# A change to a kernel

A Trainium2 kernel in raw Bass. Each change is traced through the code before it is run; then its result is given, and at the end why.

## The inputs

From the reference program:

~~~python
D_MODEL = 1024
BATCH = 1
SEQ = 256
DEPTH = 2
HEAD_DIM = 64
HEADS_PER_GROUP = 4
GROUP_WIDTH = HEADS_PER_GROUP * HEAD_DIM
N_MIXERS = 4
D_MIX = N_MIXERS * GROUP_WIDTH
MLA_Q_RANK = 192
MLA_KV_RANK = 128
MLA_NOPE_DIM = HEAD_DIM
MLA_ROPE_DIM = 32
MLA_V_DIM = HEAD_DIM
ROPE_THETA = 10000.0
Q_BLOCK = 128
MOBA_BLOCK = 256
MOBA_TOPK = 3
MOBA_Q_CHUNK = 32
CONV_WIDTH = 31
NUM_BUCKETS = 32
MAX_DISTANCE = 1024
NORM_EPS = 1e-6
COLS_MLA = MLA_Q_RANK + MLA_KV_RANK + MLA_ROPE_DIM
COLS_SB = 3 * GROUP_WIDTH
COLS_MOBA = 3 * GROUP_WIDTH
COLS_CONV = 2 * GROUP_WIDTH
COLS_GATE = D_MIX
D_IN_PROJ = COLS_MLA + COLS_SB + COLS_MOBA + COLS_CONV + COLS_GATE
SPLITS = [COLS_MLA, COLS_MLA + COLS_SB, COLS_MLA + COLS_SB + COLS_MOBA,
          COLS_MLA + COLS_SB + COLS_MOBA + COLS_CONV]
CHUNK = 64
N_MIXERS_2 = 2
GLA_HEADS = 4
GLA_DK = D_MODEL // 2
GLA_DV = D_MODEL
GLA_DK_HEAD = GLA_DK // GLA_HEADS
GLA_DV_HEAD = GLA_DV // GLA_HEADS
GLA_GATE_RANK = 16
MAX_REL = 128
def setup_inputs(seed=0):
    out = dict(first_inputs(seed))
    for name, value in second_inputs(seed + 1).items():
        if name != "x":
            out[name + "_2"] = value
    return out
def setup_inputs(seed=0):
    import zlib
    import numpy as np
    out = dict(_drawn_inputs(seed))
    spreads = {}
    factors = {'mla_q_norm_g': 5.222,
     'mla_kv_norm_g': 2.984,
     'conv_ln_b': 3.386,
     'gla_b_gk_2': 7.111,
     'gla_g_norm_2': 23.59,
     'att_b_in_2': 7.52,
     'att_rel_bias_2': 5.903}
    for name, (base, spread) in spreads.items():
        noise = np.random.default_rng([zlib.crc32(name.encode()), seed]).standard_normal(out[name].shape)
        drawn = base * np.exp(spread * noise) if base else spread * noise
        out[name] = __import__('jax').numpy.asarray(drawn.astype(out[name].dtype))
    for name, factor in factors.items():
        out[name] = (out[name] * factor).astype(out[name].dtype)
    return out
~~~

## The kernel

This version passes the check below. Parts that the changes do not touch are left out, as marked.

~~~python
from contextlib import ExitStack
import math
import concourse.bass as bass
from concourse import mybir
import numpy as np
F32 = mybir.dt.float32
U32 = mybir.dt.uint32
I32 = mybir.dt.int32
ALU = mybir.AluOpType
ACT = mybir.ActivationFunctionType
P = 128
S = 256
NT = S // P
D = 1024
KC = D // P
# ... lines 16 to 29 left out
UNIT = 2048
SLOTS = 5
# ... lines 32 to 34 left out
T1 = U1 // SLOTS
# ... lines 36 to 55 left out
GROUPS = 16
# ... lines 57 to 60 left out
NG = 16 + AG
N_GLA = DEPTH * U1
N_FF0 = N_GLA + NG
N_ATT = N_FF0 + 2 * GROUPS + 15
N_FF1 = N_ATT + 16
SEVEN = GROUPS - 1
GW_AT = [w + w // 2 for w in range(16)]
GA_AT = [3 * a + 2 for a in range(AG - 1)] + [NG - 1]
ADA_1 = [N_GLA + n for n in GA_AT] + [N_FF0 + 3 + 3 * g for g in range(SEVEN - 1)] + [N_FF0 + 2 + 3 * (SEVEN - 1)]
# ... lines 70 to 72 left out
class Event:
    def __init__(self, sem, per):
        self.sem, self.per = sem, per
    def at(self, layer, k):
        return layer * self.per + k if self.per else k
class Chain:
    def __init__(self, eng, sem):
        self.eng, self.sem, self.base, self.n = eng, sem, 0, 0
    def enter(self, turn, per):
        self.start, self.per = self.base + self.n, per
        self.base, self.n = self.start + turn * per, 0
    def leave(self, turns):
        assert self.n == self.per, ("steps in the loop", self.n)
        self.base, self.n = self.start + turns * self.per, 0
    def do(self, ins):
        ins.then_inc(self.sem, 1)
        self.n += 1
# ... lines 90 to 92 left out
    def sync(self, back=0):
        self.eng.wait_ge(self.sem, self.base + self.n - back)
def build(nc, x, units, cols, small, post_g, consts, onehot, rel_bias, ccol, colb_in, ada_rows,
          ln_rows, low_in, gk_in, att_line, v_row, out):
    with ExitStack() as ctx:
# ... lines 98 to 101 left out
        def event(name, per):
            return Event(sem(name), per)
        bank = [ctx.enter_context(nc.psum_tensor(f"bank{i}", [P, 512], F32)) for i in range(8)]
        G, A = bank[:4], bank[4:]
# ... lines 106 to 111 left out
        raw = sb("raw", [P, SLOTS, UNIT])
        xt = sb("xt", [P, NT, D])
        xs = sb("xs", [P, NT, D])
        hT = sb("hT", [P, KC, S])
        gateT = sb("gateT", [P, KC, S])
        yT = sb("yT", [P, KC, S])
# ... lines 118 to 132 left out
        cact = sb("cact", [P, KC])
# ... lines 134 to 149 left out
        wlow = sb("wlow", [P, KC, 16])
        wgk = sb("wgk", [17, GLA])
        arena = sb("arena", [P, ARENA])
        def views(offset=0):
            at = [offset]
            def view(*dims):
                n = math.prod(dims)
# ... lines 157 to 193 left out
        shsc = view2(4 * KC)
        ucoef = view2(4, 2, KC)
        ytmp = view2(NT, D)
        stay = 3 * D + 2 * D + 4 * KC + 8 * KC + NT * D
# ... lines 198 to 201 left out
        cum = state[:, 2]
        epos, eneg, eend = view3(H, S), view3(H, S), view3(H, S)
        qf, qb, kf, kb, ke = (view3(H, S) for _ in range(5))
        ken = view3(NT, H, P)
        vg = yT.rearrange("p k s -> p (k s)").rearrange("p (t d) -> p t d", t=NT)
# ... lines 207 to 219 stand in the diff
        landed = [sem(f"landed{i}") for i in range(SLOTS)]
        used = [sem(f"used{i}") for i in range(SLOTS)]
        x_in, const_in, rel_in, relb_in, line_in, bias_ready, rr_out, y_out = (sem(n) for n in (
            "x_in", "const_in", "rel_in", "relb_in", "line_in", "bias_ready", "rr_out", "y_out"))
        layer_in = event("layer_in", 48)
        act_step, dve_step = sem("act_step"), sem("dve_step")
# ... lines 226 to 271 left out
        u_act, u_dve = event("u_act", 4), event("u_dve", 4)
        y_part = event("y_part", 3)
        xn_ready, xu_ready = event("xn_ready", 2), event("xu_ready", 1)
        lowp_ready, low_ready, lgp_ready, las_ready = (sem(n) for n in ("lowp_ready", "low_ready", "lgp_ready", "las_ready"))
        la_ready, cump_ready, cum_ready, decay_ready = (sem(n) for n in ("la_ready", "cump_ready", "cum_ready", "decay_ready"))
        qkm_ready, vg_ready, gate_ready = sem("qkm_ready"), sem("vg_ready"), sem("gate_ready")
        attp_ready, att_ready, kep_ready, ken_ready = (sem(n) for n in ("attp_ready", "att_ready", "kep_ready", "ken_ready"))
# ... lines 279 to 289 stand in the diff
        v4_ready, oq_ready = event("v4_ready", 2), event("oq_ready", 1)
        def wait_landed(eng, turns, n):
            eng.wait_ge(landed[n % SLOTS], 16 * (turns + n // SLOTS + 1))
        def wait_used(eng, turns, n):
            eng.wait_ge(used[n % SLOTS], turns + n // SLOTS + 1)
# ... lines 295 to 297 left out
        def _(sp):
# ... lines 299 to 302 left out
            for s in range(SLOTS):
                sp.dma_start(raw[:, s, :], units[s, :, :]).then_inc(landed[s], 16)
            with sp.Fori(1, N_UNITS // SLOTS) as i:
                for s in range(SLOTS):
                    sp.wait_ge(used[s], i)
                    sp.dma_start(raw[:, s, :], units[i * SLOTS + s, :, :]).then_inc(landed[s], 16)
# ... lines 309 to 312 left out
        def _(pool):
            pool.memset(zeros[:], 0.0).then_inc(zeros_ready, 1)
            pool.memset(relb[:], 1.0).then_inc(ones_ready, 1)
            def layer_vectors(l):
# ... lines 317 to 320 left out
                pool.dma_start(gb[:], post_g[l, :, :].to_broadcast([P, D])).then_inc(layer_in.sem, 16)
# ... lines 322 to 336 left out
            pool.dma_start(gate_row[:].rearrange("p r d -> p (r d)"), ada_rows[:, 0:3 * D].to_broadcast([P, 3 * D])).then_inc(row_in, 16)
            pool.dma_start(ln_row[:].rearrange("p g d -> p (g d)"), ln_rows[0, :, :].to_broadcast([P, 2 * D])).then_inc(lnrow_in, 16)
            pool.memset(low[0:32, :], 1.0).then_inc(low_ones, 1)
            pool.memset(att[:], 0.0).then_inc(att_zero, 1)
            def norm_rows(s):
                pool.wait_ge(xu_ready.sem, xu_ready.at(s - 1, 1))
                pool.dma_start(ln_row[:].rearrange("p g d -> p (g d)"), ln_rows[s, :, :].to_broadcast([P, 2 * D])).then_inc(lnrow_in, 16)
            norm_rows(1)
            pool.wait_ge(xn_ready.sem, xn_ready.at(0, 2))
            pool.dma_start(gate_row[:, 0, :], ada_rows[:, 3 * D:].to_broadcast([P, D])).then_inc(row_in, 16)
            pool.dma_start(vrow[:], v_row.to_broadcast([P, D])).then_inc(line2_in, 16)
# ... lines 348 to 370 left out
        def _(act):
# ... lines 372 to 379 left out
            def head_copy(h0, j, banks, again=False):
# ... lines 381 to 384 left out
                act.activation(probsT[:, b, :], banks[b][:, 0:384], ACT.Copy).then_inc(pt_ready.sem, 1)
# ... lines 386 to 389 left out
            with act.Fori(0, DEPTH) as l:
                ch.enter(l, ACT_STEPS)
                act.wait_ge(x_new.sem, x_new.at(l, 1))
                ch.do(act.activation(xs[:, 0, :], xt[:, 0, :], ACT.Square, accum_out=ss[:, 0:1]))
                act.wait_ge(x_new.sem, x_new.at(l, 2))
                act.activation(xs[:, 1, :], xt[:, 1, :], ACT.Square, accum_out=ss[:, 1:2]).then_inc(ss_ready.sem, 1)
                act.wait_ge(layer_in.sem, layer_in.at(l, 48))
                for q in range(2):
                    act.wait_ge(htp_ready.sem, htp_ready.at(l, q + 1))
                    for i in range(2):
                        c = 2 * q + i
                        act.activation(hT[:, c, :], G[q][:, i * S:(i + 1) * S], ACT.Copy,
                                       scale=col[:, C_PRE + c:C_PRE + c + 1]).then_inc(ht_act.sem, 1)
                wait_used(act, T1 * l, U_MLA1)
                for t in range(NT):
                    act.activation(mu[:, t, :], A[t][:, 0:MLA_IN], ACT.Copy).then_inc(mu_ready.sem, 1)
# ... lines 406 to 416 left out
                act.activation(qkB[:, 0], G[2][:], ACT.Copy, scale=HD_SCALE).then_inc(qk_ready.sem, 1)
                act.wait_ge(cnp_ready.sem, cnp_ready.at(l, 1))
                act.activation(cT[:, 0, :], A[2][:, 0:S], ACT.Copy, scale=col[:, C_QG:C_QG + 1]).then_inc(ct_ready.sem, 1)
                act.activation(cT[:, 2, :], A[2][:, S:2 * S], ACT.Copy, scale=col[:, C_KVG:C_KVG + 1]).then_inc(ct_ready.sem, 1)
                act.activation(cT[0:64, 1, :], A[3][0:64, 0:S], ACT.Copy,
                               scale=col[0:64, C_QG + 1:C_QG + 2]).then_inc(ct_ready.sem, 1)
                wait_used(act, T1 * l, U_BK)
                act.activation(qkB[:, 1], G[3][:], ACT.Copy).then_inc(qk_ready.sem, 1)
                act.wait_ge(up_ready.sem, up_ready.at(l, 1))
                for t in range(NT):
                    act.activation(qn[:, t].rearrange("p h d -> p (h d)"), A[t][:, 0:H * QD], ACT.Copy).then_inc(upc_ready.sem, 1)
                act.wait_ge(up_ready.sem, up_ready.at(l, 2))
                for t in range(NT):
                    kv = A[2 + t][:].rearrange("p (h d) -> p h d", h=H)
                    act.activation(kn[:, t, :, 0:HD], kv[:, :, 0:HD], ACT.Copy).then_inc(upc_ready.sem, 1)
                    act.activation(va[:, t], kv[:, :, HD:], ACT.Copy).then_inc(upc_ready.sem, 1)
                wait_used(act, T1 * l, U_V1)
                for t in range(NT):
                    act.activation(vBC[:, t, :], G[t][:], ACT.Copy).then_inc(v_ready.sem, 1)
# ... lines 436 to 444 left out
                act.activation(qkC[:, 0], G[0][:], ACT.Copy, scale=HD_SCALE).then_inc(qk_ready.sem, 1)
                wait_used(act, T1 * l, U_CK)
                act.activation(qkC[:, 1], G[1][:], ACT.Copy).then_inc(qk_ready.sem, 1)
                for i, (dst, h0, b) in enumerate(((qT, 0, A[2]), (qT, 2, A[3]), (kT, 0, A[1]), (kT, 2, A[2]))):
                    act.wait_ge(qkp_ready.sem, qkp_ready.at(l, i + 1))
                    act.activation(dst[0:QD, h0:h0 + 2, :], b[0:QD, :], ACT.Copy).then_inc(qkT_ready.sem, 1)
# ... lines 451 to 475 left out
                for i, u in enumerate((U_O2, U_O3)):
                    wait_used(act, T1 * l, u)
                    for t in range(NT):
                        last = act.activation(xs[:, t, i * 512:(i + 1) * 512], OB[i][t][:], ACT.Square,
# ... lines 480 to 484 left out
            def stage_input(s):
                act.wait_ge(coef_ready.sem, coef_ready.at(s // 2, 1))
                for q in range(2):
                    act.wait_ge(tp_ready.sem, tp_ready.at(s, q + 1))
                    for i in range(2):
# ... lines 490 to 508 stand in the diff
            act.activation(low[0:16, :], A[1][0:16, 0:S], ACT.Copy).then_inc(low_ready, 1)
            act.wait_ge(lgp_ready, 1)
            for t in range(NT):
                ch.do(act.activation(las[:, t, :], A[t][:], ACT.Abs))
# ... lines 513 to 517 left out
            for g in range(2):
                act.activation(cum[:, 2 * g:2 * g + 2, :], A[g][:], ACT.Copy).then_inc(cum_ready, 1)
# ... lines 520 to 527 left out
            for c in range(2):
                wait_used(act, 0, N_GLA + GW_AT[5 + 2 * c])
                for t in range(NT):
                    act.activation(vg[:, t, c * 512:(c + 1) * 512], A[(2 + t, t)[c]][:], ACT.Copy).then_inc(vg_ready, 1)
            def gates(g0):
                for g in (g0, g0 + 1):
                    wait_used(act, 0, N_GLA + GW_AT[8 + g])
                    act.activation(gateT[:, 2 * g:2 * g + 2, :], G[g][:], ACT.Silu).then_inc(gate_ready, 1)
            gates(0)
            act.wait_ge(kep_ready, 1)
            for t in range(NT):
                act.activation(ken[:, t].rearrange("p h d -> p (h d)"), G[2 + t][:], ACT.Copy).then_inc(ken_ready, 1)
            act.wait_ge(stp_ready, 1)
            for g in range(2):
                act.activation(state[:, 0, 2 * g:2 * g + 2, :], G[g][:], ACT.Copy).then_inc(st0_ready, 1)
# ... lines 543 to 574 left out
            relu_groups(N_FF1, 6)
        @block.vector
        def _(dve):
# ... lines 578 to 592 left out
            def ada_unit(l, a):
# ... lines 594 to 596 left out
                for i in range(2):
                    w = raw[:, n % SLOTS, i * D:(i + 1) * D]
# ... lines 599 to 608 left out
                    else:
                        ins.then_inc(used[n % SLOTS], 1)
# ... lines 611 to 661 left out
            with dve.Fori(0, DEPTH) as l:
# ... lines 663 to 666 left out
                for t in range(NT):
                    dve.tensor_scalar(xs[:, t, :], xt[:, t, :], rs[:, t:t + 1], None, ALU.mult).then_inc(xs_ready.sem, 1)
                dve.wait_ge(layer_in.sem, layer_in.at(l, 48))
                for q in range(2, 4):
                    dve.wait_ge(htp_ready.sem, htp_ready.at(l, q + 1))
                    for i in range(2):
                        c = 2 * q + i
                        dve.tensor_scalar(hT[:, c, :], G[q][:, i * S:(i + 1) * S],
# ... lines 675 to 686 left out
                for i, op in enumerate((ALU.subtract, ALU.add)):
                    dve.tensor_tensor(kn[:, :, :, HD + 16 * i:HD + 16 * (i + 1)],
                                      tmp[2 * i].unsqueeze(2).to_broadcast([P, NT, H, 16]),
                                      tmp[2 * i + 1].unsqueeze(2).to_broadcast([P, NT, H, 16]), op).then_inc(rope_ready.sem, 1)
# ... lines 691 to 704 left out
                cs = rope[:, :, 0, :].unsqueeze(2).to_broadcast([P, NT, H, 16])
                sn = rope[:, :, 1, :].unsqueeze(2).to_broadcast([P, NT, H, 16])
                tmp = rotate(qr, cs, sn, H)
                for i, op in enumerate((ALU.subtract, ALU.add)):
# ... lines 709 to 713 left out
                for b, c0, w in ZB:
                    c = slice(c0, c0 + w)
                    ch.do(dve.scalar_tensor_tensor(lbeta[:, c], b[:, 0:w], 0.0, spl[:, c], ALU.min, ALU.subtract))
                    ch.do(dve.scalar_tensor_tensor(nl[:, c], b[:, 0:w], 0.0, spl[:, c], ALU.max, ALU.add))
                ch.sync()
                for i in range(3):
# ... lines 720 to 722 left out
                    dve.tensor_tensor(v, v, keep.unsqueeze(1).to_broadcast([P, nh, P]), ALU.mult).then_inc(nl_ready.sem, 1)
# ... lines 724 to 731 left out
                def gate(g):
# ... lines 733 to 735 left out
                    if g < 3:
                        dve.scalar_tensor_tensor(gateT[:, c, :], th[:], 1.0, x, ALU.add, ALU.mult).then_inc(silu_ready.sem, 1)
                    else:
                        ch.do(dve.tensor_scalar(th[:], th[:], 0.5, 0.5, ALU.mult, ALU.add))
                        ch.sync()
                        dve.tensor_tensor(gateT[:, c, :], th[:], x, ALU.mult).then_inc(silu_ready.sem, 1)
                def gated(k, b):
                    dve.wait_ge(silu_ready.sem, silu_ready.at(l, k // 2 + 1))
                    dve.scalar_tensor_tensor(yT[:, k:k + 2, :], gateT[:, k:k + 2, :], 0.5,
# ... lines 745 to 753 left out
                for v in (v0, v1):
                    dve.tensor_tensor(v, v, keep.unsqueeze(1).to_broadcast([P, H, P]), ALU.mult).then_inc(at_ready.sem, 1)
                head_norm(8 * l, 1)
                for j in range(2 * H):
# ... lines 758 to 781 left out
                    if j == 3:
                        inv_root(4 * l + 3, 2)
                        for t in range(NT):
                            dve.tensor_scalar(cnat[:, t, :], G[2][:, t * GW:(t + 1) * GW], bag[:, t, 0:1],
                                              rs[:, t:t + 1], ALU.subtract, ALU.mult).then_inc(cnat_ready.sem, 1)
                dve.wait_ge(silu_ready.sem, silu_ready.at(l, 4))
                dve.wait_ge(cvp_ready.sem, cvp_ready.at(l, 3))
                for c in range(2):
                    dve.scalar_tensor_tensor(yT[:, 6 + c, :], G[2][:, c * S:(c + 1) * S],
                                             col[:, C_PWB + c:C_PWB + c + 1], gateT[:, 6 + c, :],
# ... lines 792 to 801 left out
                for t in range(NT):
                    for i in range(2):
                        ch.do(dve.scalar_tensor_tensor(xs[:, t, i * 512:(i + 1) * 512], OB[i][t][:],
# ... lines 805 to 807 left out
                    dve.tensor_tensor(xt[:, t, :], xt[:, t, :], xs[:, t, :], ALU.add).then_inc(x_new.sem, 1)
            ch.leave(DEPTH)
            def coefficients(lay):
                dve.wait_ge(modc_psum.sem, modc_psum.at(lay, 1))
                dve.wait_ge(colb_ready, 16)
                dve.tensor_tensor(shsc[:], A[0][:, 0:4 * KC], colb[:, B_ADA + 32 * lay:B_ADA + 32 * (lay + 1)],
                                  ALU.add).then_inc(modc_used.sem, 1)
                dve.wait_ge(modc_used.sem, modc_used.at(lay, 1))
                for i in range(2):
                    s = 2 * lay + i
# ... lines 818 to 830 left out
            def gate_rows(lay):
                dve.wait_ge(row_in, 16 * (lay + 1))
                for r, (g, h, b) in enumerate(zip((0, 0, 1, 1), (0, 1, 0, 1), ROWB[lay])):
                    dve.wait_ge(modr_psum.sem, modr_psum.at(lay, 1 + r // 3))
                    row = gate_row[:, GATE_ROW[lay, g], h * 512:(h + 1) * 512]
# ... lines 836 to 840 left out
            def stage_input(s):
                for q in range(2, 4):
                    dve.wait_ge(tp_ready.sem, tp_ready.at(s, q + 1))
                    for i in range(2):
                        c = 2 * q + i
                        dve.tensor_scalar(hT[:, c, :], TB[s][q][:, i * S:(i + 1) * S], ucoef[:, s, 0, c:c + 1],
                                          ucoef[:, s, 1, c:c + 1], ALU.mult, ALU.add).then_inc(u_dve.sem, 1)
            def ada_unit_1(n, idx):
                c0 = 2 * (idx % 4)
                wait_landed(dve, 0, n)
                dst = ada[:, idx // 4 * D:(idx // 4 + 1) * D]
                for i in range(2):
                    w = raw[:, n % SLOTS, i * D:(i + 1) * D]
                    cc = cact[:, c0 + i:c0 + i + 1]
                    if c0 + i == 0:
                        ins = dve.tensor_scalar(dst, w, cc, None, ALU.mult)
                    else:
                        if i == 0:
                            wait_used(dve, 0, ADA_1[idx - 1])
                        ins = dve.scalar_tensor_tensor(dst, w, cc, dst, ALU.mult, ALU.add)
                    if i == 0:
                        ch.do(ins)
                        ch.sync()
                    else:
                        ins.then_inc(used[n % SLOTS], 1)
            def residual(s, first, last):
                lay, g = s // 2, s % 2
                dve.wait_ge(gate_used.sem, gate_used.at(lay, g + 1))
                if s > 0:
                    dve.wait_ge(xu_ready.sem, xu_ready.at(s - 1, 1))
                for h in range(2):
                    wait_used(dve, 0, (first, last)[h])
                    c = slice(h * 512, (h + 1) * 512)
                    for t in range(NT):
                        ch.do(dve.tensor_tensor(ytmp[:, t, c], G[2 * h + t][:], gate_row[:, GATE_ROW[lay, g], c], ALU.mult))
# ... lines 876 to 881 left out
            def last_residual(s, last):
                lay, g = s // 2, s % 2
                for t in range(NT):
                    for h in range(2):
                        c = slice(h * 512, (h + 1) * 512)
                        if 2 * t + h < 3:
                            dve.wait_ge(y_part.sem, y_part.at(lay, 2 * t + h + 1))
                        else:
                            wait_used(dve, 0, last)
                        ch.do(dve.tensor_tensor(ytmp[:, t, c], G[2 * h + t][:], gate_row[:, GATE_ROW[lay, g], c], ALU.mult))
# ... lines 892 to 898 left out
            def deep_norm(s):
# ... lines 900 to 906 left out
                for t in range(NT):
                    dve.tensor_scalar(xs[:, t, :], xt[:, t, :], bag[:, t, 0:1], rs[:, t:t + 1], ALU.subtract,
                                      ALU.mult).then_inc(xn_ready.sem, 1)
            def x_rows(s):
                dve.wait_ge(xn_ready.sem, xn_ready.at(s, 2))
                dve.wait_ge(lnrow_in, 16 * (s + 1))
                for t in range(NT):
# ... lines 914 to 922 stand in the diff
                ch.do(dve.tensor_tensor(hsum[:, k, 0], a[1][0], a[1][1], ALU.add))
                ch.do(dve.tensor_tensor(hsum[:, k, 2], a[0][0], a[1][0], ALU.subtract))
                ch.sync(1)
# ... lines 926 to 935 stand in the diff
                ch.do(dve.tensor_tensor(w[:, 1], b[1][1], w[:, 0], ALU.subtract))
                ch.sync()
                dve.tensor_tensor(w[:, 3], w[:, 1], b[1][0], ALU.subtract).then_inc(wsum_ready.sem, 1)
            def seven_sums(last):
                p = [b[:] for b in SB]
# ... lines 941 to 952 left out
                ch.do(dve.tensor_tensor(c[1][0], c[1][0], p[3], ALU.subtract))
                ch.sync(2)
                dve.tensor_tensor(c[0][1], c[0][1], p[2], ALU.add).then_inc(seven_ready.sem, 1)
            def half_residual(s, h):
                lay, g = s // 2, s % 2
                c = slice(h * 512, (h + 1) * 512)
                dve.wait_ge(seven_ready.sem, seven_ready.at(lay, 1))
                for t in range(NT):
                    ch.do(dve.tensor_tensor(ytmp[:, t, c], ytmp[:, t, c], gate_row[:, GATE_ROW[lay, g], c], ALU.mult))
                for t in range(NT):
                    ch.sync(1)
                    ch.do(dve.scalar_tensor_tensor(xt[:, t, c], xt[:, t, c], ALPHA, ytmp[:, t, c], ALU.mult, ALU.add))
# ... lines 965 to 980 stand in the diff
                dve.wait_ge(xu_ready.sem, xu_ready.at(s - 1, 1))
# ... lines 982 to 989 stand in the diff
            gate_rows(0)
            ada_unit_1(ADA_1[0], 0)
            dve.wait_ge(las_ready, 1)
            for t in range(NT):
                dve.scalar_tensor_tensor(la[:, t, :], A[t][:], 0.0, las[:, t, :], ALU.min, ALU.subtract).then_inc(la_ready, 1)
            ada_unit_1(ADA_1[1], 1)
# ... lines 996 to 1006 left out
            for a in (2, 3):
                ada_unit_1(ADA_1[a], a)
            dve.wait_ge(att_zero, 1)
            for t in range(NT):
                dve.wait_ge(attp_ready, t + 1)
                for i, m in enumerate((lower, upper)):
                    if i:
                        dve.wait_ge(att_ready, 2 * t + 1)
                    dve.copy_predicated(att[:, :, t, :], m.unsqueeze(1).to_broadcast([P, H, P]),
# ... lines 1016 to 1027 left out
            for a in (4, 5):
                ada_unit_1(ADA_1[a], a)
# ... lines 1030 to 1032 left out
            for t in range(NT):
                for h in range(H):
                    dve.tensor_scalar(xs[:, t, h * S:(h + 1) * S], A[2 * t + h // 2][:, (h % 2) * S:(h % 2 + 1) * S],
                                      rs[:, 4 * t + h:4 * t + h + 1], None, ALU.mult).then_inc(og_ready, 1)
            for q in range(4):
                dve.wait_ge(ogp_ready, q + 1)
                for i in range(2):
# ... lines 1040 to 1052 stand in the diff
            coefficients(1)
            stage_input(2)
            x_rows(1)
            def queries(qd):
                dve.wait_ge(bc_ready.sem, bc_ready.at(qd, 1))
# ... lines 1058 to 1066 left out
            def four_heads(qd, more=True):
# ... lines 1068 to 1081 left out
                dve.tensor_scalar(yT[:, 2 * qd:2 * qd + 2, :], G[3][:].rearrange("p (c s) -> p c s", c=2), 1.0, None,
# ... lines 1083 to 1086 left out
            gate_rows(1)
            value_rows(0)
            for qd in range(H - 1):
                four_heads(qd)
            four_heads(H - 1, more=False)
# ... lines 1092 to 1098 stand in the diff
            x_rows(3)
        @block.tensor
        def _(pe):
            def unit_t(turns, n, act_t, b, stage=None):
                s = n % SLOTS
                wait_landed(pe, turns, n)
                for c in range(2):
                    for k in range(KC):
                        if c == 0 and stage is not None:
                            wait_input(stage, k)
                        mm = pe.matmul(b[:, c * S:(c + 1) * S], raw[:, s, k * 256 + c * P:k * 256 + (c + 1) * P],
                                       act_t[:, k, :], start=(k == 0), stop=(k == KC - 1))
                mm.then_inc(used[s], 1)
            def unit_n(turns, n, act_t, banks, half, width=512):
                s = n % SLOTS
                wait_landed(pe, turns, n)
                for t in range(NT):
                    for k in range(4):
                        mm = pe.matmul(banks[t][:, 0:width], act_t[:, 4 * half + k, t * P:(t + 1) * P],
                                       raw[:, s, k * 512:k * 512 + width],
                                       start=(half == 0 and k == 0), stop=(half == 1 and k == 3))
                mm.then_inc(used[s], 1)
# ... lines 1121 to 1144 left out
            with pe.Fori(0, DEPTH) as l:
                pe.wait_ge(xs_ready.sem, xs_ready.at(l, 2))
                for q in range(4):
                    for i in range(2):
                        for t in range(NT):
                            mm = pe.transpose(G[q][:, i * S + t * P:i * S + (t + 1) * P],
                                              xs[:, t, (2 * q + i) * P:(2 * q + i + 1) * P], ident)
# ... lines 1152 to 1154 left out
                unit_n(T1 * l, U_MLA0, hT, A[0:2], 0, MLA_IN)
                unit_n(T1 * l, U_MLA1, hT, A[0:2], 1, MLA_IN)
                unit_t(T1 * l, U_CA, hT, G[0])
                unit_t(T1 * l, U_CG, hT, G[1])
                unit_t(T1 * l, U_BQ, hT, G[2])
# ... lines 1160 to 1166 left out
                unit_t(T1 * l, U_BK, hT, G[3])
# ... lines 1168 to 1178 left out
                unit_n(T1 * l, U_V0, hT, G[0:2], 0)
                unit_n(T1 * l, U_V1, hT, G[0:2], 1)
# ... lines 1181 to 1193 left out
                unit_t(T1 * l, U_CQ, hT, G[0])
                unit_t(T1 * l, U_CK, hT, G[1])
# ... lines 1196 to 1232 left out
                for j in range(2 * H):
                    if j % 2 == 0:
                        if j >= 2:
                            pe.wait_ge(silu_ready.sem, silu_ready.at(l, j // 2))
                        unit_t(T1 * l, U_GATE[j // 2], hT, G[1])
# ... lines 1238 to 1273 left out
                unit_n(T1 * l, U_O0, yT, OB[0], 0)
# ... lines 1275 to 1282 left out
                unit_n(T1 * l, U_O1, yT, OB[1], 0)
                pe.wait_ge(y_ready.sem, y_ready.at(l, 5))
                unit_n(T1 * l, U_O2, yT, OB[0], 1)
                unit_n(T1 * l, U_O3, yT, OB[1], 1)
            def modulation(lay):
                wait_used(pe, 0, (N_GLA - 1, N_ATT - 3)[lay])
                for m, part in enumerate((0, 1, 3, 4)):
                    for j in range(KC):
                        c = part * D + j * P
                        mm = pe.matmul(A[0][:, m * KC + j:m * KC + j + 1], ada[:, c:c + P], ones[:, 0:1], start=True, stop=True)
                mm.then_inc(modc_psum.sem, 1)
                for b, c in zip(ROWB[lay], (2 * D, 2 * D + 512, 5 * D, 5 * D + 512)):
                    if b is A[0]:
                        pe.wait_ge(modc_used.sem, modc_used.at(lay, 1))
# ... lines 1297 to 1306 left out
                                              src[:, t, (2 * q + i) * P:(2 * q + i + 1) * P], ident)
                        if t == NT - 1:
                            mm.then_inc(tp_ready.sem, 1)
            def wait_input(s, k):
                if k < 4:
# ... lines 1312 to 1338 stand in the diff
                    for i in range(KC):
                        mm = pe.matmul(A[2 * c][:, 0:S], raw[:, n % SLOTS, i * 256 + c * P:i * 256 + (c + 1) * P],
                                       hT[:, i, :], start=(i == 0), stop=(i == KC - 1))
                    mm.then_inc((last_up.sem, used[n % SLOTS])[c], 1)
                n += 1
                wait_landed(pe, 0, n)
                pe.wait_ge(seven_ready.sem, seven_ready.at(s // 2, 1))
                for c in range(2):
                    pe.wait_ge(hid_ready.sem, hid_ready.at(s // 2, SEVEN + 1 + c))
                    for t in range(NT):
                        for h in range(2):
                            mm = pe.matmul(G[2 * h + t][:], hid[:, k, c, t * P:(t + 1) * P],
                                           raw[:, n % SLOTS, c * D + h * 512:c * D + (h + 1) * 512], start=c == 0, stop=c == 1)
# ... lines 1352 to 1360 stand in the diff
                for b in SB:
# ... lines 1362 to 1371 stand in the diff
            stage_input(0, xt)
            pe.wait_ge(gla_in, 32)
            pe.wait_ge(u_dve.sem, 4)
            for k in range(KC):
                wait_input(0, k)
                mm = pe.matmul(A[1][0:16, 0:S], wlow[:, k, :], hT[:, k, :], start=(k == 0), stop=(k == KC - 1))
            mm.then_inc(lowp_ready, 1)
            for w in range(2):
                unit_t(0, N_GLA + GW_AT[w], hT, G[w])
# ... lines 1381 to 1385 left out
            for w in range(2, 4):
                unit_t(0, N_GLA + GW_AT[w], hT, G[w])
# ... lines 1388 to 1393 left out
            for half in range(2):
                unit_n(0, N_GLA + GW_AT[4 + half], hT, A[2:4], half)
            pe.wait_ge(cum_ready, 2)
            for half in range(2):
                unit_n(0, N_GLA + GW_AT[6 + half], hT, A[0:2], half)
            for g in range(2):
                pe.wait_ge(qkm_ready, 2 * g + 2)
                unit_t(0, N_GLA + GW_AT[8 + g], hT, G[g])
# ... lines 1402 to 1438 left out
            for g in range(2, 4):
                unit_t(0, N_GLA + GW_AT[8 + g], hT, G[g])
            pe.wait_ge(og_ready, 8)
            for q in range(4):
                if q == 2:
                    pe.wait_ge(gate_ready, 4)
                for i in range(2):
                    for t in range(NT):
                        mm = pe.transpose(G[q][:, i * S + t * P:i * S + (t + 1) * P],
                                          xs[:, t, (2 * q + i) * P:(2 * q + i + 1) * P], ident)
                mm.then_inc(ogp_ready, 1)
            pe.wait_ge(yg_ready, 8)
            for w in range(4):
                unit_n(0, N_GLA + GW_AT[12 + w], yT, G[2 * (w % 2):2 * (w % 2) + 2], w // 2)
            stage_input(1, xs)
# ... lines 1454 to 1456 left out
            stage_input(2, xs)
            def value_unit(qd):
                n = N_ATT + 3 * qd + 2
                wait_landed(pe, 0, n)
                for t in range(NT):
                    for k in range(KC):
                        mm = pe.matmul(G[2][:, t * GW:(t + 1) * GW], hT[:, k, t * P:(t + 1) * P],
                                       raw[:, n % SLOTS, k * GW:(k + 1) * GW], start=(k == 0), stop=(k == KC - 1))
                mm.then_inc(used[n % SLOTS], 1)
            def out_part(n, b, t, k0, k1, start=False, stop=False):
                for k in range(k0, k1):
                    mm = pe.matmul(b[:], yT[:, k, t * P:(t + 1) * P], raw[:, n % SLOTS, (k % 4) * 512:(k % 4 + 1) * 512],
# ... lines 1469 to 1486 left out
            def four_heads(qd, more=True):
# ... lines 1488 to 1491 left out
                if more:
                    unit_t(0, N_ATT + 3 * (qd + 1), hT, G[0])
                else:
                    pe.wait_ge(oq_ready.sem, 2)
                    unit_n(0, N_ATT + 12, yT, G[0:2], 0)
# ... lines 1497 to 1501 left out
                if more:
                    unit_t(0, N_ATT + 3 * (qd + 1) + 1, hT, G[1])
# ... lines 1504 to 1511 left out
                else:
# ... lines 1513 to 1518 left out
                    out_part(N_ATT + 13, G[3], 1, 0, 4, start=True).then_inc(used[(N_ATT + 13) % SLOTS], 1)
            wait_input(2, 1)
            unit_t(0, N_ATT, hT, G[0], 2)
            unit_t(0, N_ATT + 1, hT, G[1])
# ... lines 1523 to 1529 left out
            mm.then_inc(used[(N_ATT + 14) % SLOTS], 1)
            unit_n(0, N_ATT + 15, yT, G[2:4], 1)
            stage_input(3, xs)
            net(3, N_FF1, 6)
# ... lines 1534 to 1565 left out
def t_unit(w, c0):
    return w[:, c0:c0 + 256].reshape(KC, P, 256).transpose(1, 0, 2).reshape(P, UNIT)
# ... lines 1568 to 1578 left out
def lay_out(i):
# ... lines 1580 to 1615 left out
    part = [None] * NG
    for n, u in zip(GW_AT + GA_AT, ws + ada1[:AG]):
        part[n] = u
    units += part
    for l in range(DEPTH):
        w1, w2 = i["ff_w1_2"][l], i["ff_w2_2"][l]
        f1 = [t_unit(w1, 256 * g) for g in range(GROUPS)]
        f2 = [w2[256 * g:256 * (g + 1)].reshape(2, P, D).transpose(1, 0, 2).reshape(P, UNIT) for g in range(GROUPS)]
        units.append(f1[0])
        for g in range(1, SEVEN):
# ... lines 1626 to 1628 left out
        units.append(f2[SEVEN - 1])
        if l == 0:
            units.append(ada1[AG + SEVEN - 1])
        units += [f1[SEVEN], f2[SEVEN]]
        if l == 0:
            w, wo = i["att_w_in_2"][0], i["att_w_out_2"][0]
            for qd in range(H):
                units += [t_unit(w, part * D + GW * qd) for part in range(3)]
# ... lines 1637 to 1646 left out
    return {
# ... lines 1648 to 1651 left out
        "low": low.reshape(KC, P, 16).transpose(1, 0, 2).reshape(P, KC * 16),
# ... lines 1653 to 1664 left out
~~~

## The check

Each version is built for the chip and then run in the instruction-level simulator with its race detector on. The run must end, and the outputs must be finite and agree with the reference within bounds. A version can fail by a data race, a semaphore race, a deadlock, NaN or inf, wrong values, a read of memory that it has not written, or a refusal by the build. The simulator fills memory that was never written with NaN and refuses most reads of bytes that still belong to an earlier tile.

## Change 1, to the kernel above

~~~diff
--- before.py
+++ after.py
@@ -207,13 +207,16 @@
         att = view3(H, NT, P)
         view4 = views(stay)
         hsum = view4(3, 4, P)
-        relu = view4(3, 2, S)
+        relu = view4(2, S)
         hid = view4(3, 2, S)
         tline = view4(H, S)
         tcur = view4(H, S)
         vrow = view4(D)
         vcur = view4(GW)
         bcur = view4(4)
+        tsum = view4(4, 4, P)
+        prod = view4(7, P)
+        csum = view4(7, P)
         qk4 = view4(2, 2, S)
         v4 = view4(NT, GW)
         rr_dram = nc.dram_tensor("rr_scratch", (H, 384), F32, kind="Internal").ap()
@@ -279,11 +282,14 @@
         stp_ready, st0_ready, st_ready = sem("stp_ready"), sem("st0_ready"), sem("st_ready")
         og_psum, og_sq, og_ready, ogp_ready, yg_ready = (sem(n) for n in (
             "og_psum", "og_sq", "og_ready", "ogp_ready", "yg_ready"))
-        relu_ready, hid_ready = event("relu_ready", GROUPS + 1), event("hid_ready", GROUPS + 1)
+        relu_ready, hid_ready = event("relu_ready", 3), event("hid_ready", GROUPS + 1)
         hsum_ready, wsum_ready, seven_ready = event("hsum_ready", SEVEN), event("wsum_ready", SEVEN), event("seven_ready", 1)
+        up_half, prod_ready = event("up_half", SEVEN - 1), event("prod_ready", 2 * (SEVEN - 1))
+        tsum_ready, usum_ready = event("tsum_ready", 1), event("usum_ready", SEVEN - 1)
         last_up, bank_free = event("last_up", 1), event("bank_free", 1)
         GATE_ROW = {(0, 0): 0, (0, 1): 1, (1, 0): 0, (1, 1): 2}
-        wsum = [b[:].rearrange("p a b -> p (a b)").rearrange("p (i n) -> p i n", i=4) for b in (yT, gateT, xs)]
+        wsum = yT[:].rearrange("p a b -> p (a b)").rearrange("p (i n) -> p i n", i=4)
+        usum = [b[:].rearrange("p a b -> p (a b)").rearrange("p (i k n) -> p i k n", i=4, k=4) for b in (xs, gateT)]
         SB = G + A[1:4]
         bc_ready, cur_ready = event("bc_ready", 1), event("cur_ready", 2)
         qa_ready, ka_ready = event("qa_ready", 2), event("ka_ready", 2)
@@ -490,19 +496,23 @@
                         c = 2 * q + i
                         act.activation(hT[:, c, :], TB[s][q][:, i * S:(i + 1) * S], ACT.Identity,
                                        scale=ucoef[:, s, 0, c:c + 1], bias=ucoef[:, s, 1, c:c + 1]).then_inc(u_act.sem, 1)
-            def relu_group(turns, n, k):
-                wait_used(act, turns, n)
-                act.activation(relu[:, k], A[0][:], ACT.Relu).then_inc(relu_ready.sem, 1)
             def relu_groups(n0, per):
-                step = per // 3
-                relu_group(0, n0, 0)
-                for g in range(SEVEN - 1):
-                    relu_group(0, n0 + 1 + step * g, (g + 1) % 3)
-                n, k = n0 + step * SEVEN, SEVEN % 3
-                act.wait_ge(last_up.sem, last_up.at(n0 == N_FF1, 1))
-                act.activation(relu[:, k, 0], A[0][:, 0:S], ACT.Relu).then_inc(relu_ready.sem, 1)
+                step, lay = per // 3, n0 == N_FF1
+                wait_used(act, 0, n0)
+                act.activation(relu[:].rearrange("p c s -> p (c s)"), A[0][:], ACT.Relu).then_inc(relu_ready.sem, 1)
+                for g in range(1, SEVEN):
+                    act.wait_ge(up_half.sem, up_half.at(lay, g))
+                    if g > 1:
+                        act.wait_ge(hid_ready.sem, hid_ready.at(lay, g))
+                    act.activation(prod[:, 0:4].rearrange("p i n -> p (i n)"), A[0][:], ACT.Copy).then_inc(prod_ready.sem, 1)
+                    wait_used(act, 0, n0 + 1 + step * (g - 1))
+                    act.activation(prod[:, 4:7].rearrange("p i n -> p (i n)"), A[0][:, 0:3 * P], ACT.Copy).then_inc(prod_ready.sem, 1)
+                n = n0 + step * SEVEN
+                act.wait_ge(last_up.sem, last_up.at(lay, 1))
+                act.wait_ge(hid_ready.sem, hid_ready.at(lay, 1))
+                act.activation(relu[:, 0], A[0][:, 0:S], ACT.Relu).then_inc(relu_ready.sem, 1)
                 wait_used(act, 0, n)
-                act.activation(relu[:, k, 1], A[2][:, 0:S], ACT.Relu).then_inc(relu_ready.sem, 1)
+                act.activation(relu[:, 1], A[2][:, 0:S], ACT.Relu).then_inc(relu_ready.sem, 1)
             stage_input(0)
             act.wait_ge(lowp_ready, 1)
             act.wait_ge(low_ones, 1)
@@ -914,9 +924,47 @@
                     ch.do(dve.tensor_tensor(xt[:, t, :], xs[:, t, :], ln_row[:, 0, :], ALU.mult))
                 ch.sync()
                 dve.tensor_tensor(xt[:], xt[:], ln_row[:, 1, :].unsqueeze(1).to_broadcast([P, NT, D]), ALU.add).then_inc(xu_ready.sem, 1)
-            def square(s, g, k):
-                dve.wait_ge(relu_ready.sem, relu_ready.at(s // 2, g + 1))
-                dve.tensor_tensor(hid[:, k], relu[:, k], relu[:, k], ALU.mult).then_inc(hid_ready.sem, 1)
+            def square(s):
+                dve.wait_ge(relu_ready.sem, relu_ready.at(s // 2, 1))
+                dve.tensor_tensor(hid[:, 0], relu[:], relu[:], ALU.mult).then_inc(hid_ready.sem, 1)
+            def token_sums(s):
+                for c in range(4):
+                    dve.wait_ge(u_act.sem, u_act.at(s, c + 1))
+                    dve.wait_ge(u_dve.sem, u_dve.at(s, c + 1))
+                b = [[hT[:, 4 * k:4 * k + 4, t * P:(t + 1) * P] for t in range(NT)] for k in range(2)]
+                ch.do(dve.tensor_tensor(tsum[:, 0], b[0][1], b[0][0], ALU.subtract))
+                ch.do(dve.tensor_tensor(tsum[:, 2], b[1][1], b[0][1], ALU.subtract))
+                ch.sync(1)
+                ch.do(dve.tensor_tensor(tsum[:, 1], b[1][1], tsum[:, 0], ALU.subtract))
+                ch.sync()
+                dve.tensor_tensor(tsum[:, 3], b[1][0], tsum[:, 1], ALU.subtract).then_inc(tsum_ready.sem, 1)
+            def up_sums(n, g):
+                w = raw[:, n % SLOTS, :].rearrange("p (k n) -> p k n", k=KC)
+                a = [[w[:, 4 * k:4 * k + 4, c * P:(c + 1) * P] for k in range(2)] for c in range(2)]
+                u = usum[g % 2]
+                wait_landed(dve, 0, n)
+                ch.do(dve.tensor_tensor(u[:, 0], a[1][0], a[1][1], ALU.add))
+                ch.do(dve.tensor_tensor(u[:, 2], a[0][0], a[1][0], ALU.subtract))
+                ch.sync(1)
+                ch.do(dve.tensor_tensor(u[:, 1], u[:, 0], a[0][0], ALU.subtract))
+                ch.sync()
+                dve.tensor_tensor(u[:, 3], a[0][1], u[:, 1], ALU.subtract).then_inc(usum_ready.sem, 1)
+            def up_half_sums(s, g):
+                dve.wait_ge(prod_ready.sem, prod_ready.at(s // 2, 2 * g - 1))
+                ch.do(dve.tensor_tensor(csum[:, 0:5:4], prod[:, 0:1].to_broadcast([P, 2, P]), prod[:, 1:3], ALU.add))
+                ch.sync()
+                ch.do(dve.tensor_tensor(csum[:, 5], csum[:, 4], prod[:, 3], ALU.add))
+                ch.sync()
+            def up_rest_sums(s, g):
+                dve.wait_ge(prod_ready.sem, prod_ready.at(s // 2, 2 * g))
+                ch.do(dve.tensor_tensor(csum[:, 6], csum[:, 4], prod[:, 5], ALU.add))
+                ch.do(dve.tensor_tensor(csum[:, 2:4], csum[:, 5:6].to_broadcast([P, 2, P]), prod[:, 4:6], ALU.add))
+                ch.sync(1)
+                ch.do(dve.tensor_tensor(csum[:, 1], csum[:, 6], prod[:, 6], ALU.add))
+                ch.sync()
+                c = csum[:, 0:4].rearrange("p i n -> p (i n)")
+                dve.scalar_tensor_tensor(hid[:, g % 3].rearrange("p c s -> p (c s)"), c, 0.0, c, ALU.max,
+                                         ALU.mult).then_inc(hid_ready.sem, 1)
             def hidden_sums(s, g, k):
                 a = [[hid[:, k, c, t * P:(t + 1) * P] for c in range(2)] for t in range(NT)]
                 dve.wait_ge(hid_ready.sem, hid_ready.at(s // 2, g + 1))
@@ -926,10 +974,10 @@
                 ch.do(dve.tensor_tensor(hsum[:, k, 1], hsum[:, k, 0], a[0][0], ALU.subtract))
                 ch.sync()
                 dve.tensor_tensor(hsum[:, k, 3], a[0][1], hsum[:, k, 1], ALU.subtract).then_inc(hsum_ready.sem, 1)
-            def weight_sums(turns, n, k):
+            def weight_sums(n):
                 b = [[raw[:, n % SLOTS, c * D + h * 512:c * D + (h + 1) * 512] for h in range(2)] for c in range(2)]
-                w = wsum[k]
-                wait_landed(dve, turns, n)
+                w = wsum
+                wait_landed(dve, 0, n)
                 ch.do(dve.tensor_tensor(w[:, 0], b[0][1], b[0][0], ALU.subtract))
                 ch.do(dve.tensor_tensor(w[:, 2], b[1][1], b[0][1], ALU.subtract))
                 ch.sync(1)
@@ -965,16 +1013,22 @@
                 ch.sync()
             def groups(s, n0, per):
                 step, lay = per // 3, s // 2
-                square(s, 0, 0)
+                token_sums(s)
+                up_sums(n0 + 1, 1)
+                square(s)
                 hidden_sums(s, 0, 0)
+                x_rows(s - 1)
                 for g in range(SEVEN - 1):
-                    weight_sums(0, n0 + 2 + step * g, g % 3)
-                    square(s, g + 1, (g + 1) % 3)
+                    up_half_sums(s, g + 1)
+                    weight_sums(n0 + 2 + step * g)
+                    up_rest_sums(s, g + 1)
                     hidden_sums(s, g + 1, (g + 1) % 3)
+                    if g < SEVEN - 2:
+                        up_sums(n0 + 1 + step * (g + 1), g + 2)
                     if per == 9:
                         ada_unit_1(ADA_1[AG + g], AG + g)
                 n = n0 + 1 + step * (SEVEN - 1)
-                weight_sums(0, n, (SEVEN - 1) % 3)
+                weight_sums(n)
                 if per == 9:
                     ada_unit_1(ADA_1[AG + SEVEN - 1], AG + SEVEN - 1)
                 dve.wait_ge(gate_used.sem, gate_used.at(lay, 2))
@@ -982,8 +1036,8 @@
                 seven_sums(n)
                 k = SEVEN % 3
                 for c in range(2):
-                    dve.wait_ge(relu_ready.sem, relu_ready.at(lay, SEVEN + 1 + c))
-                    dve.tensor_tensor(hid[:, k, c], relu[:, k, c], relu[:, k, c], ALU.mult).then_inc(hid_ready.sem, 1)
+                    dve.wait_ge(relu_ready.sem, relu_ready.at(lay, 2 + c))
+                    dve.tensor_tensor(hid[:, k, c], relu[:, c], relu[:, c], ALU.mult).then_inc(hid_ready.sem, 1)
                     half_residual(s, c)
             coefficients(0)
             stage_input(0)
@@ -1040,13 +1094,11 @@
                     c = 2 * q + i
                     dve.scalar_tensor_tensor(yT[:, c, :], G[q][:, i * S:(i + 1) * S], colb[:, B_GN + c:B_GN + c + 1],
                                              gateT[:, c, :], ALU.mult, ALU.mult).then_inc(yg_ready, 1)
-            for a in (6, 7):
+            for a in (6, 7, 8):
                 ada_unit_1(ADA_1[a], a)
             residual(0, N_GLA + GW_AT[14], N_GLA + GW_AT[15])
             deep_norm(0)
             stage_input(1)
-            ada_unit_1(ADA_1[8], 8)
-            x_rows(0)
             groups(1, N_FF0, 9)
             last_residual(1, N_ATT - 1)
             deep_norm(1)
@@ -1092,7 +1144,6 @@
             residual(2, N_FF1 - 2, N_FF1 - 1)
             deep_norm(2)
             stage_input(3)
-            x_rows(2)
             groups(3, N_FF1, 6)
             last_residual(3, N_FF1 + 2 * GROUPS - 1)
             deep_norm(3)
@@ -1312,27 +1363,54 @@
                     pe.wait_ge(u_act.sem, u_act.at(s, k + 1))
                 else:
                     pe.wait_ge(u_dve.sem, u_dve.at(s, k - 3))
-            def seven_products(s, turns, n, g, k, stop=False):
+            def seven_products(s, n, g, part=None, stop=False):
+                k = g % 3
                 b = [[raw[:, n % SLOTS, c * D + h * 512:c * D + (h + 1) * 512] for h in range(2)] for c in range(2)]
                 a = [[hid[:, k, c, t * P:(t + 1) * P] for c in range(2)] for t in range(NT)]
-                w = wsum[k]
                 def product(i, x, y):
                     return pe.matmul(SB[i][:], x, y, start=False, stop=stop)
-                wait_landed(pe, turns, n)
-                pe.wait_ge(hid_ready.sem, hid_ready.at(s // 2, g + 1))
-                product(0, a[0][0], b[0][0])
-                product(1, a[0][1], b[1][0])
-                pe.wait_ge(hsum_ready.sem, hsum_ready.at(s // 2, g + 1))
-                product(2, hsum[:, k, 3], b[1][1])
-                pe.wait_ge(wsum_ready.sem, wsum_ready.at(s // 2, g + 1))
-                product(4, hsum[:, k, 0], w[:, 0])
-                product(6, hsum[:, k, 2], w[:, 2])
-                product(5, hsum[:, k, 1], w[:, 1])
-                product(3, a[1][1], w[:, 3]).then_inc(used[n % SLOTS], 1)
+                if part != 1:
+                    wait_landed(pe, 0, n)
+                    pe.wait_ge(hid_ready.sem, hid_ready.at(s // 2, g + 1))
+                    product(0, a[0][0], b[0][0])
+                    product(1, a[0][1], b[1][0])
+                if part != 0:
+                    pe.wait_ge(hsum_ready.sem, hsum_ready.at(s // 2, g + 1))
+                    product(2, hsum[:, k, 3], b[1][1])
+                    pe.wait_ge(wsum_ready.sem, wsum_ready.at(s // 2, g + 1))
+                    product(4, hsum[:, k, 0], wsum[:, 0])
+                    product(6, hsum[:, k, 2], wsum[:, 2])
+                    product(5, hsum[:, k, 1], wsum[:, 1])
+                    product(3, a[1][1], wsum[:, 3]).then_inc(used[n % SLOTS], 1)
+            def up_products(s, n, g, part):
+                lay = s // 2
+                w = raw[:, n % SLOTS, :].rearrange("p (k n) -> p k n", k=KC)
+                u = usum[g % 2]
+                def product(i, x, y):
+                    for k in range(4):
+                        mm = pe.matmul(A[0][:, i * P:(i + 1) * P], x(k), y(k), start=k == 0, stop=k == 3)
+                    return mm
+                if part == 0:
+                    wait_landed(pe, 0, n)
+                    if g == 1:
+                        pe.wait_ge(relu_ready.sem, relu_ready.at(lay, 1))
+                    else:
+                        pe.wait_ge(prod_ready.sem, prod_ready.at(lay, 2 * g - 2))
+                    product(0, lambda k: w[:, k, 0:P], lambda k: hT[:, k, 0:P])
+                    product(1, lambda k: w[:, 4 + k, 0:P], lambda k: hT[:, 4 + k, 0:P])
+                    pe.wait_ge(tsum_ready.sem, tsum_ready.at(lay, 1))
+                    pe.wait_ge(usum_ready.sem, usum_ready.at(lay, g))
+                    product(2, lambda k: u[:, 1, k], lambda k: tsum[:, 1, k])
+                    product(3, lambda k: u[:, 2, k], lambda k: tsum[:, 2, k]).then_inc(up_half.sem, 1)
+                else:
+                    pe.wait_ge(prod_ready.sem, prod_ready.at(lay, 2 * g - 1))
+                    product(0, lambda k: w[:, 4 + k, P:S], lambda k: tsum[:, 3, k])
+                    product(1, lambda k: u[:, 0, k], lambda k: tsum[:, 0, k])
+                    product(2, lambda k: u[:, 3, k], lambda k: hT[:, 4 + k, P:S]).then_inc(used[n % SLOTS], 1)
             def last_group(s, n):
                 k = SEVEN % 3
                 wait_landed(pe, 0, n)
-                pe.wait_ge(relu_ready.sem, relu_ready.at(s // 2, SEVEN))
+                pe.wait_ge(prod_ready.sem, prod_ready.at(s // 2, 2 * SEVEN - 2))
                 for c in range(2):
                     if c == 1:
                         pe.wait_ge(bank_free.sem, bank_free.at(s // 2, 1))
@@ -1352,9 +1430,6 @@
                             if c == 1 and 2 * t + h < 3:
                                 mm.then_inc(y_part.sem, 1)
                 mm.then_inc(used[n % SLOTS], 1)
-            def first_product(s, turns, n, g):
-                pe.wait_ge(relu_ready.sem, relu_ready.at(s // 2, g))
-                unit_t(turns, n, hT, A[0])
             def net(s, n0, per):
                 step = per // 3
                 unit_t(0, n0, hT, A[0], s)
@@ -1362,10 +1437,12 @@
                     pe.matmul(b[:], zeros[:, 0:P], zeros[:], start=True, stop=False)
                 for g in range(SEVEN - 1):
                     n = n0 + 1 + step * g
-                    first_product(s, 0, n, g + 1)
-                    seven_products(s, 0, n + 1, g, g % 3)
+                    up_products(s, n, g + 1, 0)
+                    seven_products(s, n + 1, g, 0)
+                    up_products(s, n, g + 1, 1)
+                    seven_products(s, n + 1, g, 1)
                 n = n0 + 1 + step * (SEVEN - 1)
-                seven_products(s, 0, n, SEVEN - 1, (SEVEN - 1) % 3, True)
+                seven_products(s, n, SEVEN - 1, stop=True)
                 last_group(s, n + step - 1)
             modulation(0)
             pe.wait_ge(x_new.sem, 2 * DEPTH + 2)
~~~

### Trace

**Step 1. The hunks in order.**
- Arena: `relu` shrinks from three slots to one; `tsum`, `prod` and `csum` are added; `qk4` and `v4` move.
- Events: `relu_ready` is 3 per layer. `up_half` (14), `prod_ready` (28), `tsum_ready` (1) and `usum_ready` (14) are new. `wsum` becomes one buffer over `yT`, and `usum` is two buffers, `xs` and `gateT`.
- ACT: `relu_groups` copies A[0] into `prod` twice per group.
- DVE: `token_sums`, `up_sums`, `up_half_sums` and `up_rest_sums` are new. `square` serves group 0 only, and `weight_sums` loses its slot index.
- DVE order: `x_rows(s - 1)` moves into `groups`, `ada_unit_1(ADA_1[8], 8)` moves before `residual(0, ...)`.
- PE: `seven_products` splits in two parts, `up_products` replaces `first_product`, and `net` interleaves them.

**Step 2. Space.** With H = 4, the view4 words are 1536+512+1536+1024+1024+1024+256+4+2048+896+896+1024+512 = 12292, up 2816. The view3 set has at least 3072 (`state`, three planes) + 3072 + 5120 + 1024 + 1024 = 13312. The size of ARENA and the start of view3 are in lines left out; nothing printed shows an overflow.

**Step 3. Is the algebra right?** With a[c][k] the transposed weight blocks and b[k][t] the token blocks, `u0 = a10+a11`, `u1 = u0-a00`, `u2 = a00-a10`, `u3 = a01-u1`; `tsum0 = b01-b00`, `tsum1 = b11-tsum0`, `tsum2 = b11-b01`, `tsum3 = b10-tsum1`. Products: p0=a00·b00, p1=a01·b10, p2=u1·tsum1, p3=u2·tsum2, p4=a11·tsum3, p5=u0·tsum0, p6=u3·b11. Outputs: csum0=p0+p1; csum4=p0+p2; csum5=csum4+p3; csum6=csum4+p5; csum2=csum5+p4; csum3=csum5+p5; csum1=csum6+p6. These are the Winograd sums, with p4's sign absorbed by the negated T4. The order c0t0, c0t1, c1t0, c1t1 matches `hid[c, s]`, and max(c,0)·c equals the squared relu. Slice `0:5:4` picks rows 0 and 4, two rows against `prod[:, 1:3]`. The values hold.

**Step 4. A[0] and its written-bits.** Each product runs k = 0..3 with `start=k == 0` before the next starts. By the PSUM page a start clears bits across the bank but leaves data, so finished columns survive. Part 0 waits `relu_ready` 1 at g = 1, then `prod_ready` 2g-2; part 1 waits 2g-1. ACT reads after `up_half` g and after `used`. For g = 14 the waits are 26 and 27, and `last_group` waits 28. The bank is never read and written together.

**Step 5. `prod`, `csum`, `relu`.** ACT's refill for g waits `hid_ready` at g, which is met by `up_rest_sums(g-1)`; that operation follows chain waits covering all reads of `prod`. `hidden_sums` waits on the same group's `hid_ready`, so the next `csum` write follows the last read. ACT rewrites `relu[:, 0]` after `hid_ready` 1. Event totals are 3, 14, 28, 14 and 17, matching the declared periods.

**Step 6. `hT` and `tsum`.** `token_sums` waits `u_act` and `u_dve` for 1..4 at stage s, so all eight chunks exist. The `hT` reads and `tsum` writes are ordered.

**Step 7. `usum` and the moved `x_rows`.** `up_sums(.., 1)` fills `gateT`; in trip g = 0, `up_sums(.., 2)` fills `xs`. `x_rows` reads `xs` in chained operations and syncs before its last add, so `xs` is free. In trip g the write for g+2 follows `prod_ready` 2g+2, which lies behind `up_products(g)` on PE. Group 14 is the last fill, in trip 12. This reuse is covered.

**Step 8. Can a weight slot stall?** In stage 1, trip g needs unit n0+4+3g, which reuses the slot of n0+3g-1 = f2[g-1]. PE releases that without anything still pending on DVE. For g = 0 it is n0-1, the unit of ada 8, now consumed earlier. Ada 8 itself needs unit index 19 of the part, which PE releases once `yg_ready` is 8. Stage 3 needs n0+3+2g, behind n0-2+2g = f2[g-2]. No cycle.

**Step 9. The single `wsum`, inside the loop.** Question: can `weight_sums` for g overwrite what `seven_products(g-1)` part 1 still reads? Before it, `up_half_sums(s, g + 1)` waits `prod_ready` at 2g+1. That copy needs `up_half` g+1, raised by a PE matmul issued after `seven_products(g-1)` part 1. The TensorE page gives program-order completion to matmuls. Trip 1 waits for 3, trip 13 for 27; group 12's reads are over before group 13's sums are written.

**Step 10. The single `wsum`, after the loop.** In trip g = 13 the DVE does `up_half_sums(14)`, writes `wsum` for group 13, does `up_rest_sums(14)`, then `hidden_sums(14)`. Next comes `weight_sums(n)` for group 14, with no `up_half_sums` ahead of it.

PE meanwhile runs `up_products(14, part 1)` and then `seven_products(13, part 1)`, which reads `wsum[:, 0]`, `[:, 2]`, `[:, 1]`, `[:, 3]`. The DVE's latest wait reaching PE is `prod_ready` 28, which comes from `used` raised by `up_products(14, 1)`, before those four reads.

Could a landed wait close it? In stage 1 group 14's unit is n0+43 and its load waits for slot unit n0+38 = f2[12]. Group 13's unit is n0+41. Trip 13's ada unit n0+42 depends only on n0+37, and its `wait_used` names a unit that DVE itself released. In stage 3 the unit is n0+29, behind n0+24, while f2[13] is n0+28. `hidden_sums(14)` waits on DVE's own `hid_ready`. The wait `gate_used` comes later.

So `dve.tensor_tensor(w[:, 0], ...)` and `w[:, 2]` write `yT` with nothing ordering them after PE's reads `product(4, hsum[:, k, 0], wsum[:, 0])` and `product(6, ...)`. The former index g % 3 put group 14 in slot 2, last read by group 11; the removal of the slots took away that cover.

**Step 11. Remaining buffers.** `hid[g % 3]` and `hsum[k]` keep three slots, so group 14 touches those of group 11, long finished. Last-group `hid[:, 0]` replaces group 12, whose reads precede `up_half` 14.

**Step 12. Weighing.** The arithmetic, PSUM use, space as far as printed, and loads all hold. The one fault is the unguarded `wsum` rewrite at group 14, present in both stages. It is a missing ordering on every schedule, met first in stage 1; wrong values would be only a possible consequence. The forecast is a data race between DVE writes and PE reads of `yT`.

Verdict before the run: it fails with a data race (chance of passing: 5 in 100).

### Result

The version failed with a data race.

~~~text
RaceCondition: Single-core race (core 0)
WRITE(yT) without proper synchronization with prior op READ(yT) which is PE instruction #1579, but this WRITE is only synchronized with PE instructions through #1577.
Prior Instruction I-4968 :  PE Matmult wait:S[wsum_ready]>=14 out=[dt.float32@bank5_set:[[512, 128], [1, 512]]] in=[dt.float32@yT_set:[[2048, 128], [1, 512]], dt.float32@arena_set+7776:[[21104, 128], [1, 128]]] start_tensor_calc=False stop_tensor_calc=False tile_size=(128, 128) tile_position=(0, 0) 
Current Instruction I-2374 : DVE TensorTensor wait:S[landed3]>=416 out=[dt.float32@yT_set:[[2048, 128], [1, 512]]] in=[dt.float32@raw_set+6656:[[10240, 128], [1, 512]], dt.float32@raw_set+6144:[[10240, 128], [1, 512]]] op=AluOpType.subtract  update:S[dve_step]++1
~~~

## Trying a fix

Step 10 found this: I-2374 is the first subtract of `weight_sums(n)`, writing `wsum[:, 0]`; I-4968, PE #1579, is `product(4, ...)` of group 13 into bank5, under `wsum_ready` 14. DVE's ordering stops at #1577. DVE must wait for group 13's `used` release.

~~~diff
--- before.py
+++ after.py
@@ -1029,4 +1029,5 @@
                         ada_unit_1(ADA_1[AG + g], AG + g)
                 n = n0 + 1 + step * (SEVEN - 1)
+                wait_used(dve, 0, n0 + 2 + step * (SEVEN - 2))
                 weight_sums(n)
                 if per == 9:
~~~

`product(3, ...)` of group 13 is the last read of `wsum` and raises `used` for unit n0+41 in stage 1 and n0+28 in stage 3, exactly the units awaited. PE needs only sums that DVE has already issued, so no cycle forms. In stage 1 the slot's next release follows a reload that waits for this one, and in stage 3 the slot has no later release, so the count is safe. The remaining risk is a later fault in the tail or stage 3 hidden by the stop. Chance of passing: 86 in 100.

The patched version passed the check.

The patched version passed in both stages; it was not run on a chip. The wait cures the fault: the DVE now stays behind group 13's four `wsum` reads. It waits on the release raised by the last of those reads, and the DVE's later work stands behind it too. The single buffer and the rest of the change stay. `groups` serves stages 1 and 3, so one line mends both.

## Why change 1 failed

The rule comes from the Trainium skill's architecture overview: engines order only through semaphores, and unsynced access to one memory is a real hazard.

In the earlier kernel, `g % 3` put group 14 in slot 2, a different buffer from group 13's slot 1 and last read by group 11. A chip could take overwritten sums; not run.

The trace in hindsight. The forecast was right, and step 10 decided it. Steps 9 and 10 hold, with the 27 of step 9 and the units 43, 41 and 38 of step 10; step 8 has one equation that is too wide.

Step 2 rested on left-out lines. The message adds a row of 21104 words for the arena; the view4 set ends at 7264 + 12292 = 19556, so it fits, and the build did run. The start of view3 stays unprinted. In step 8 the stage 3 equation n0-2+2g = f2[g-2] holds only from g = 2: for g = 0 the unit is n0-2, one of the attention's, and for g = 1 it is n0, the first up unit, and PE releases both, so the conclusion stands. Step 8 leans partly on left-out lines of `lay_out`; the patched version, with the same order of units, ends its run.

To carry over. When rotating buffers are merged into one and a loop's other waits happen to guard the reuse, check the last use after the loop separately: find the wait there that covers the final in-loop reads on the other engine.
